# A change to a kernel

A Trainium2 kernel in raw Bass. Each change is traced through the code before it is run; then its result is given, and at the end why.

## The inputs

From the reference program:

~~~python
D_MODEL = 1024
BATCH = 1
SEQ = 256
DEPTH = 2
GRID_W = 64
CTX_LEN = 256
HEAD_DIM = 64
A_HEADS = (D_MODEL // HEAD_DIM) // 2
A_KV_HEADS = 2
A_WIDTH = A_HEADS * HEAD_DIM
B_HEADS = (D_MODEL // HEAD_DIM) // 2
B_WIDTH = B_HEADS * HEAD_DIM
DECAY_LORA = 64
ICLR_LORA = 64
GATE_LORA = 128
C_HEADS = D_MODEL // HEAD_DIM
C_KV_HEADS = 4
C_WIDTH = C_HEADS * HEAD_DIM
WINDOW = 128
Q_BLOCK = 128
D_FF = 2816
N_MOD = 9
ROPE_THETA = 10000.0
EPS = 1e-6
GN_EPS = 64e-5
NEG_BIG = -1e30
A_COLS = A_WIDTH + 2 * A_KV_HEADS * HEAD_DIM
A_SPLITS = (A_WIDTH, A_WIDTH + A_KV_HEADS * HEAD_DIM)
RWKV_COLS = 3 * B_WIDTH + 2 * DECAY_LORA + 2 * ICLR_LORA + GATE_LORA
RWKV_SPLITS = (B_WIDTH, 2 * B_WIDTH, 3 * B_WIDTH, 3 * B_WIDTH + 2 * DECAY_LORA,
               3 * B_WIDTH + 2 * DECAY_LORA + 2 * ICLR_LORA)
EVEN_COLS = A_COLS + RWKV_COLS
ODD_COLS = C_WIDTH + 2 * C_KV_HEADS * HEAD_DIM
ODD_SPLITS = (C_WIDTH, C_WIDTH + C_KV_HEADS * HEAD_DIM)
ATTN_QBLOCK = 128
def setup_inputs(seed=0):
    out = dict(first_inputs(seed))
    for name, value in second_inputs(seed + 1).items():
        if name != "x":
            out[name + "_2"] = value
    return out
def setup_inputs(seed=0):
    import zlib
    import numpy as np
    out = dict(_drawn_inputs(seed))
    spreads = {}
    factors = {'q_gain': 8.0,
     'k_gain': 8.0,
     'rwkv_w2': 4.206,
     'rwkv_k_k': 6.811,
     'rwkv_k_a': 4.948,
     'rwkv_gn_w': 8.0,
     'rwkv_gn_b': 8.0,
     'sink': 8.0,
     'l0_norm_2': 5.519,
     'l0_b_mod_2': 3.897,
     'l0_mla_q_norm_2': 8.0,
     'l0_mla_w_uq_2': 4.408,
     'l0_mla_kv_norm_2': 8.0,
     'l0_mlstm_conv_b_2': 64.0,
     'l0_mlstm_b_i_2': 63.922,
     'l0_mlstm_norm_2': 6.803,
     'l1_norm_2': 3.949,
     'l1_b_mod_2': 4.035,
     'l1_gla_norm_2': 8.0,
     'l1_na_rpb_2': 8.0}
    for name, (base, spread) in spreads.items():
        noise = np.random.default_rng([zlib.crc32(name.encode()), seed]).standard_normal(out[name].shape)
        drawn = base * np.exp(spread * noise) if base else spread * noise
        out[name] = __import__('jax').numpy.asarray(drawn.astype(out[name].dtype))
    for name, factor in factors.items():
        out[name] = (out[name] * factor).astype(out[name].dtype)
    return out
~~~

## The kernel

This version passes the check below. Parts that the changes do not touch are left out, as marked.

~~~python
from contextlib import ExitStack
import numpy as np
import concourse.bass as bass
from concourse import mybir
F32 = mybir.dt.float32
ALU = mybir.AluOpType
ACT = mybir.ActivationFunctionType
AX = mybir.AxisListType
P = 128
D = 1024
KT = D // P
TC = 256
T = 2 * TC
TT = T // P
DFF = 2816
FT = DFF // P
GRID_W = 64
HD = 64
# ... lines 19 to 24 left out
CHUNK = 64
NCH = T // CHUNK
BLOCK_LEVELS = (2, 4, 8, 16, 32)
CTX, LAT, ALL = (0, TC), (TC, T), (0, T)
VECS = [("c", 16), ("c2", 16), ("bmod0", 72), ("bmod1", 72), ("bm0", 24), ("bm1", 24), ("qgain", 1), ("kgain", 1), ("mu", 30), ("w0", 8), ("a0", 8),
        ("kk", 4), ("ka", 4), ("rk", 4), ("gnw", 4), ("gnb", 4), ("sink", 16), ("fgain", 8),
        ("n0", 8), ("qn", 3), ("kvn", 2), ("cw", 24), ("cb", 8), ("bi", 1), ("bf", 1), ("mn", 4),
        ("n1", 8), ("bg", 4), ("gln", 4), ("fn", 8)]
CONSTS = [("ident", P), ("ones", P), ("blk", P), ("rot", P), ("rotm", P), ("ident64", 64), ("sel_i", 64),
          ("sel_f", 64), ("mu", 7 * P), ("ml", 7 * P), ("su", P), ("sl", P), ("iu", P), ("il", P),
          ("nu", P), ("nl", P), ("cosa", TC), ("sina", TC), ("cosme", TC), ("sinme", TC), ("cosmo", TC),
          ("sinmo", TC), ("cosmk", TC), ("sinmk", TC), ("wmask", 2 * TC), ("namask", 2 * TC), ("reset", T), ("padkeys", 1)]
SMALL = [("w2", 512), ("a2", 512), ("g2", 512), ("wg", 256)]
# ... lines 38 to 57 left out
GAIN_NORMS = [("fgain", 0, 6), ("fn", 4, 9)]
FFNS = [(ALL, 2 * KT), (ALL, 8 * KT), (ALL, 72 + 2 * KT), (LAT, 72 + 8 * KT)]
LINEARS = [("even_in", 21, 1), ("odd_in", 12, 4), ("l0_in", 30, 6), ("l1_in", 29, 7)]
# ... lines 61 to 63 left out
def linear_copies_before(p, who):
    return 2 + sum((n + 1 - who) // 2 for _, n, _ in LINEARS[:p])
# ... lines 66 to 73 left out
def units_before(a):
    return sum(len(attention_units(which)) for which in ATTENTIONS[:a])
def build(nc, xin, ctx2, stream_k, stream_f, vecs, consts, small, nabias, out):
    VO, NV = offsets(VECS)
    CO, NCST = offsets(CONSTS)
    SO, NS = offsets(SMALL)
    with ExitStack() as ctx:
        def sb(name, shape):
            return ctx.enter_context(nc.sbuf_tensor(name, shape, F32))
        def sem(name):
            return ctx.enter_context(nc.semaphore(name))
        X = sb("residual_stream", [P, KT, T])
# ... lines 86 to 91 stand in the diff
        smallw = sb("small_weights", [P, NS])
# ... lines 93 to 99 stand in the diff
        pb = [ctx.enter_context(nc.psum_tensor(f"bank{i}", [P, 512], F32)) for i in range(8)]
        def V(name, i=0, n=1):
            return vec[:, VO[name][0] + i:VO[name][0] + i + n]
        def C(name, i=0, n=None):
            o, w = CO[name]
            return cst[:, o + i:o + i + (w if n is None else n)]
        def S(name, p0, p1, i, n):
            o = SO[name][0]
            return smallw[p0:p1, o + i:o + i + n]
        def tiles(ap, n=P):
            return ap.rearrange("p (a n) -> p a n", n=n)
        def over(ap, n):
            return ap.unsqueeze(1).to_broadcast([ap.shape[0], n, ap.shape[1]])
        def along(ap, n):
            return ap.unsqueeze(2).to_broadcast([ap.shape[0], ap.shape[1], n])
# ... lines 115 to 155 left out
        def setup_vector(dve):
# ... lines 157 to 164 left out
            dve.tensor_scalar(omka[:, :], V("ka", 0, 4), -1.0, 1.0, ALU.mult, ALU.add)
            dve.tensor_tensor(mu_rest[:, :], V("mu", 0, 15), V("mu", 15, 15), ALU.add)
            dve.drain()
            dve.tensor_scalar(mu_rest[:, :], mu_rest[:, :], -1.0, 1.0, ALU.mult, ALU.add)
        def mods_scalar(act):
            act.activation(conds[:, :, :].rearrange("p c k -> p (c k)"), V("c", 0, 4 * KT), ACT.Silu).then_inc(conds_ready, 1)
# ... lines 171 to 181 left out
        def mods_vector(dve, b, done):
            lo, hi = MOD_BATCHES[b]
            dve.wait_ge(slab_done, done)
            dve.tensor_tensor(MODS[:, lo:hi, :], pb[7][:, 0:2 * (hi - lo)].rearrange("p (m s) -> p m s", s=2),
                              along(V("bmod0", lo, hi - lo), 2), ALU.add)
            dve.drain()
            for q in range(lo // KT, hi // KT):
                group = MODS[:, q * KT:(q + 1) * KT, :]
                if q in MOD_SCALES:
                    dve.tensor_scalar(group, group, 1.0, None, ALU.add)
                    if MOD_SCALES[q] is not None:
                        dve.drain()
                        dve.tensor_tensor(group, group, along(V(MOD_SCALES[q], 0, KT), 2), ALU.mult)
# ... lines 195 to 198 left out
        def square_tiles(act, cols, x_ready, x0):
            a, b = cols
            for kt in range(KT):
                if x_ready is not None:
                    act.wait_ge(x_ready, x0 + kt)
                act.activation(SQ[:, kt, a:b], X[:, kt, a:b], ACT.Square).then_inc(squared, 1)
        def root(act, cols, bank, place):
            a, b = cols
            act.wait_ge(summed, place + 1)
            act.activation(WORK[:, 0, a:b], pb[bank][:, a:b], ACT.Sqrt, bias=epsb[:, 0:1], scale=1.0 / D)\
               .then_inc(rooted, 1)
        def norm_scalar(act, n, x_ready=None, x0=0):
            cols, shift, scale, bank, place = NORMS[n]
            square_tiles(act, cols, x_ready, x0)
            root(act, cols, bank, place)
            act.wait_ge(mods_ready, (1, 2, 2, 3, 3, 4, 4, 5)[n])
            for kt in range(KT):
                act.wait_ge(scaled, place * KT + kt + 1)
                for s, p, q in segments(cols):
                    ins = act.activation(H[:, kt, p:q], H[:, kt, p:q], ACT.Identity,
                                         bias=MODS[:, shift + kt, s:s + 1], scale=MODS[:, scale + kt, s:s + 1])
                ins.then_inc(modulated, 1)
        def sum_squares(pe, cols, bank, place):
            a, b = cols
            for kt in range(KT):
                pe.wait_ge(squared, place * KT + kt + 1)
                mm = pe.matmul(pb[bank][:, a:b], C("ones"), SQ[:, kt, a:b], start=kt == 0, stop=kt == KT - 1)
# ... lines 226 to 228 left out
        def norm_vector(dve, n):
            (a, b), _, _, bank, place = NORMS[n]
# ... lines 231 to 235 left out
        def gain_norm_scalar(act, g, x_ready, x0):
            _, bank, place = GAIN_NORMS[g]
            square_tiles(act, LAT, x_ready, x0)
# ... lines 239 to 241 left out
        def gain_norm_vector(dve, g):
# ... lines 243 to 247 left out
            for kt in range(KT):
                dve.scalar_tensor_tensor(out=X[:, kt, a:b], in0=X[:, kt, a:b], scalar=V(gain, kt),
# ... lines 250 to 268 left out
        def linear_copies(eng, copy, p, who):
            stage, n, _ = LINEARS[p]
# ... lines 271 to 281 left out
        def linear_scalar(act, p):
            linear_copies(act, lambda d, s: act.activation(d, s, ACT.Copy), p, 0)
# ... lines 284 to 287 left out
        def add_tiles(dve, cols, gate, slabs_each, n0, bank0, added):
            with dve.Fori(0, KT // 4) as i:
                for k in range(4):
                    dve.wait_ge(slab_done, i * (4 * slabs_each) + (n0 + slabs_each * (k + 1)))
                    for s, p, q in segments(cols):
                        x = X[:, bass.ds(i * 4 + k, 1), p:q].rearrange("p o t -> p (o t)")
                        g = MODS[:, bass.ds(i * 4 + (gate + k), 1), s:s + 1].rearrange("p o t -> p (o t)")
                        ins = dve.scalar_tensor_tensor(out=x, in0=pb[bank0 + k][:, p:q], scalar=g, in1=x,
                                                       op0=ALU.mult, op1=ALU.add)
                    ins.then_inc(added, 1)
# ... lines 298 to 389 left out
        PROBS = WORK[:, 24:27, :]
        def attend_tensor(pe, a):
# ... lines 392 to 396 left out
            for it in range(n + 3):
                if it < n:
                    pairs, nk, _, _ = attention_operands(which, *units[it])
# ... lines 400 to 415 left out
                if 0 <= u < n:
                    _, nk, _, ch = attention_operands(which, *units[u])
# ... lines 418 to 425 left out
        def attend_vector(dve, a):
# ... lines 427 to 431 left out
            for it in range(n + 4):
                if it < n:
                    t, b, qt = units[it]
                    nk = attention_operands(which, t, b, qt)[1]
                    sc, st = score_bank[it % 3], stat[:, it % 3, :]
# ... lines 437 to 441 left out
                    if which == "na":
                        bias = WORK[:, 0:8, :].rearrange("p a (b k) -> p (a b) k", k=TC)[:, it, :]
                        dve.tensor_tensor(sc[:, TC:T], sc[:, TC:T], bias, ALU.add)
                        dve.drain()
                    ins = dve.tensor_reduce(st[:, 0:1], sc[:, 0:nk], AX.X, ALU.max, negate=True)
                    if which == "odd":
                        dve.drain()
                        sink = V("sink", 8 * (t // 4) + 4 * b + t % 4)
                        ins = dve.scalar_tensor_tensor(out=st[:, 0:1], in0=sink, scalar=-1.0, in1=st[:, 0:1],
                                                       op0=ALU.mult, op1=ALU.min)
                        if qt == 3:
                            dve.drain()
                            ins = dve.tensor_scalar(st[:, 0:1], st[:, 0:1], 0.0, None, ALU.min)
                    ins.then_inc(max_ready, 1)
                u = it - 1
                if 0 <= u < n:
                    nk = attention_operands(which, *units[u])[1]
                    st, probs = stat[:, u % 3, :], PROBS[:, u % 3, 0:nk]
# ... lines 460 to 469 left out
                    dve.tensor_scalar(probs, probs, st[:, 3:4], None, ALU.mult).then_inc(probs_scaled, 1)
# ... lines 471 to 478 left out
        def attend_scalar(act, a):
# ... lines 480 to 482 left out
            for it in range(n + 2):
                if it < n:
                    t, b, qt = units[it]
                    nk = attention_operands(which, t, b, qt)[1]
                    st = stat[:, it % 3, :]
# ... lines 488 to 494 left out
                    act.activation(PROBS[:, it % 3, 0:nk], score_bank[it % 3][:, 0:nk], ACT.Exp, bias=st[:, 0:1],
                                   accum_out=st[:, 1:2]).then_inc(probs_ready, 1)
                u = it - 2
                if 0 <= u < n:
# ... lines 499 to 502 left out
                    act.activation(WORK[:, 22 + u % 2, 0:nk], pb[2 + u % 2][:, 0:nk], ACT.Copy)\
# ... lines 504 to 512 left out
        def rotate(dve, jobs, scale, scratch, turned):
            for i, (x, bank, cos, sin) in enumerate(jobs):
                tmp = scratch[:, i, :]
                dve.scalar_tensor_tensor(out=tmp[:, 0:TC], in0=x[:, TC:T], scalar=scale, in1=C(cos), op0=ALU.mult,
                                         op1=ALU.mult)
                dve.wait_ge(turned, i + 1)
                dve.scalar_tensor_tensor(out=tmp[:, TC:T], in0=bank[:, TC:T], scalar=scale, in1=C(sin), op0=ALU.mult,
                                         op1=ALU.mult)
            dve.drain()
            for i, (x, _, _, _) in enumerate(jobs):
                dve.tensor_tensor(x[:, TC:T], scratch[:, i, 0:TC], scratch[:, i, TC:T], ALU.add)
        def turn_values(pe, src, n, bank0):
            for tt in range(TT):
                for j in range(n):
                    mm = pe.transpose(pb[bank0 + tt][:, j * P:(j + 1) * P], src[:, j, tt * P:(tt + 1) * P], C("ident"))
            return mm
        def even_heads_scalar(act):
# ... lines 530 to 533 left out
            for i in range(5):
                act.wait_ge(qk_summed, i + 1)
                act.activation(WORK[:, i, :], pb[i][:, :], ACT.Sqrt, bias=epsb[:, 1:2] if i < 4 else epsb[:, 0:1],
                               scale=1.0 if i < 4 else 1.0 / HD).then_inc(qk_rooted, 1)
            act.wait_ge(values_turned, 1)
            act.activation(WORK[:, 12:16, 0:P], tiles(pb[5][:, :]), ACT.Copy).then_inc(values_ready, 1)
        def even_heads_tensor(pe):
            all_copied(pe, 0, 0)
            all_copied(pe, 0, 1)
            for i in range(5):
                pe.wait_ge(qk_squared, i + 1)
                pe.matmul(pb[i][:, :], C("blk"), WORK[:, i, :], start=True, stop=True).then_inc(qk_summed, 1)
            for tt in range(TT):
                mm = pe.transpose(pb[5][:, tt * P:(tt + 1) * P], BIG[:, 5, tt * P:(tt + 1) * P], C("ident"))
            mm.then_inc(values_turned, 1)
            for i in range(5):
                pe.wait_ge(qk_normed, i + 1)
                pe.matmul(pb[i][:, TC:T], C("rot"), BIG[:, i, TC:T], start=True, stop=True).then_inc(qk_turned, 1)
        def even_heads_vector(dve):
            for i in range(5):
# ... lines 554 to 556 left out
                dve.scalar_tensor_tensor(out=BIG[:, i, :], in0=BIG[:, i, :], scalar=V("qgain" if i < 4 else "kgain"),
# ... lines 558 to 561 left out
        def odd_heads_tensor(pe):
            all_copied(pe, 1, 0)
            all_copied(pe, 1, 1)
            for i in range(8):
                pe.matmul(pb[i][:, TC:T], C("rot"), BIG[:, i, TC:T], start=True, stop=True).then_inc(q_turned, 1)
            pe.wait_ge(q_rotated, 1)
            for i in range(2):
                pe.matmul(pb[i][:, TC:T], C("rot"), BIG[:, 8 + i, TC:T], start=True, stop=True).then_inc(k_turned, 1)
# ... lines 570 to 576 left out
        def odd_heads_scalar(act):
            act.wait_ge(values_turned, 2)
            for tt in range(TT):
                ins = act.activation(WORK[:, 12 + tt, 0:2 * P], pb[2 + tt][:, 0:2 * P], ACT.Copy)
            ins.then_inc(values_ready, 1)
        UP0 = SLAB_AT["mla_up"][0]
        def mla_heads_scalar(act):
# ... lines 584 to 587 left out
            for i, n in enumerate((3, 2)):
                act.wait_ge(low_summed, i + 1)
                act.activation(WORK[:, 5 + i, :], pb[i][:, :], ACT.Sqrt, bias=epsb[:, 0:1], scale=1.0 / (n * P))\
                   .then_inc(low_rooted, 1)
            act.wait_ge(low_normed, 5)
            for h in range(8):
                act.wait_ge(slab_done, UP0 + h // 2 + 1)
                act.activation(WORK[:, h, :], pb[h][:, :], ACT.Copy, scale=96 ** -0.5).then_inc(q_copied, 1)
            act.wait_ge(slab_done, UP0 + 5)
            for t in range(4):
                act.activation(WORK[:, 8 + t, :], pb[t][:, :], ACT.Copy).then_inc(k_copied, 1)
            act.wait_ge(values_turned, 3)
            for tt in range(TT):
                ins = act.activation(WORK[:, 12 + tt, :], pb[4 + tt][:, :], ACT.Copy)
            ins.then_inc(values_ready, 1)
        def mla_heads_tensor(pe):
            all_copied(pe, 2, 0)
            all_copied(pe, 2, 1)
            for i in range(5):
                bank, first, last = (0, 0, 2) if i < 3 else (1, 3, 4)
                pe.wait_ge(low_squared, i + 1)
                mm = pe.matmul(pb[bank][:, :], C("ones"), WORK[:, i, :], start=i == first, stop=i == last)
# ... lines 610 to 629 left out
            for h in range(8):
                pe.wait_ge(*((k_copied, h + 1) if h < 4 else (v_copied, h - 3)))
                pe.matmul(pb[h][:, TC:T], C("rotm"), WORK[:, h, TC:T], start=True, stop=True).then_inc(mq_turned, 1)
            pe.wait_ge(mq_rotated, 1)
            pe.matmul(pb[0][:, TC:T], C("rotm"), BIG[:, 29, TC:T], start=True, stop=True).then_inc(mk_turned, 1)
            turn_values(pe, WORK[:, 16:20, :], 4, 4).then_inc(values_turned, 1)
        def mla_heads_vector(dve):
# ... lines 637 to 640 left out
            for i in range(5):
                dve.scalar_tensor_tensor(out=BIG[:, i, :], in0=BIG[:, i, :], scalar=V("qn", i) if i < 3 else V("kvn", i - 3),
# ... lines 643 to 659 left out
        def na_heads_scalar(act):
            all_copied(act, 3, 1)
            act.drain()
            for i in (0, 1, 8, 9, 10, 11):
                ins = act.activation(BIG[:, i, TC:T], BIG[:, i, TC:T], ACT.Copy, scale=HD ** -0.5)
            ins.then_inc(heads_ready, 1)
            act.wait_ge(values_turned, 4)
            for tt in range(TT):
                ins = act.activation(WORK[:, 12 + tt, :], pb[tt][:, :], ACT.Copy)
            ins.then_inc(values_ready, 1)
        def add_neighbours(dve, jobs):
            for x, y, before, after in jobs:
                for a, b in (CTX, LAT):
                    dve.scalar_tensor_tensor(out=y[:, a + 1:b], in0=x[:, a:b - 1], scalar=before, in1=y[:, a + 1:b],
                                             op0=ALU.mult, op1=ALU.add)
            dve.drain()
            for x, y, before, after in jobs:
                for a, b in (CTX, LAT):
                    dve.scalar_tensor_tensor(out=y[:, a:b - 1], in0=x[:, a + 1:b], scalar=after, in1=y[:, a:b - 1],
                                             op0=ALU.mult, op1=ALU.add)
            dve.drain()
        R_, K_, V_, WL, AL, GL = 5, 9, 13, 17, 18, 19
        KK = BIG[:, 0:4, :]
        EIT, FF = BIG[:, 20:24, :], BIG[:, 24:28, :]
# ... lines 684 to 690 stand in the diff
        kk_squared, kk_summed, kk_rooted, kk_ready = (sem(f"removal_key_{x}") for x in ("squared", "summed", "rms", "ready"))
        v_turned = sem("rwkv_values_transposed")
        lora_ready, rates_ready = sem("decay_and_rate_products"), sem("decay_and_rate_ready")
        decay_summed, decays_ready = sem("log_decays_summed"), sem("decays_ready")
        factors_ready = sem("alpha_beta_kappa_rho_ready")
        factors_turned, factors_by_token = sem("factors_transposed"), sem("factors_by_token_ready")
        within_ready, triangles_ready = sem("alpha_beta_products"), sem("triangles_masked")
        t_started, level_masked = sem("inverse_started"), sem("level_mask_applied")
        x_ready, x_copied = sem("off_block_product_ready"), sem("off_block_product_copied")
        z_ready, t_updated = sem("inverse_update_ready"), sem("inverse_updated")
        mixes_ready, mixes_masked = sem("kappa_rho_products"), sem("kappa_rho_masked")
        kv_ready, rhs_ready = sem("kappa_alpha_values_ready"), sem("right_sides_ready")
        solved, solved_copied = sem("right_sides_solved"), sem("solutions_copied")
        group_ready, group_added, inputs_copied = sem("group_products"), sem("group_added"), sem("state_inputs_copied")
        step_ready, state_ready = sem("state_products"), sem("state_ready")
        def wkv_features_vector(dve):
            all_copied(dve, 0, 0)
            for i in range(15):
# ... lines 709 to 711 left out
                add_neighbours(dve, [(x, y, V("mu", i), V("mu", 15 + i))])
            for j in range(4):
                dve.tensor_scalar(KK[:, j, :], BIG[:, K_ + j, :], V("kk", j), None, ALU.mult)
# ... lines 715 to 718 left out
            for j in range(4):
                dve.wait_ge(kk_rooted, j + 1)
                dve.reciprocal(WORK[:, 8 + j, :], WORK[:, 8 + j, :])
            dve.drain()
            for j in range(4):
                dve.tensor_tensor(KK[:, j, :], KK[:, j, :], WORK[:, 8 + j, :], ALU.mult)
            dve.drain().then_inc(kk_ready, 1)
        def wkv_features_scalar(act):
            act.wait_ge(shifted, 1)
            for j in range(4):
                act.activation(WORK[:, 8 + j, :], KK[:, j, :], ACT.Square).then_inc(kk_squared, 1)
            act.activation(BIG[:, WL, :], BIG[:, WL, :], ACT.Tanh)
            act.activation(BIG[:, GL, :], BIG[:, GL, :], ACT.Sigmoid).then_inc(ranks_ready, 1)
            for j in range(4):
                act.wait_ge(kk_summed, j + 1)
                act.activation(WORK[:, 8 + j, :], pb[j][:, :], ACT.Sqrt, bias=epsb[:, 0:1]).then_inc(kk_rooted, 1)
        def wkv_features_tensor(pe):
            pe.wait_ge(shifted, 1)
            turn_values(pe, BIG[:, V_:V_ + 4, :], 4, 4).then_inc(v_turned, 1)
            for j in range(4):
                pe.wait_ge(kk_squared, j + 1)
                pe.matmul(pb[j][:, :], C("blk"), WORK[:, 8 + j, :], start=True, stop=True).then_inc(kk_summed, 1)
        NLEV = 2 * len(BLOCK_LEVELS)
        def chunk_order(d):
            return list(range(NCH)) if d == 0 else [3, 2, 1, 0, 7, 6, 5, 4]
        def heads_of(j):
            return [(hb, slice(HD * hb, HD * hb + HD), slice(j * P + hb * HD, j * P + hb * HD + HD)) for hb in (0, 1)]
        def tok(i):
# ... lines 747 to 761 stand in the diff
                                o = slice(j * HD, (j + 1) * HD)
                                cc = slice(c * HD, (c + 1) * HD)
                                mm = pe.matmul(pb[hb][rows, o], st[rows, j, :], RR[rows, j, cc], start=True, stop=True)
                                if s < NCH - 1:
# ... lines 766 to 776 stand in the diff
            for i, x in enumerate((AL_, BE_, KA_)):
                for tt in range(TT):
                    mm = pe.transpose(pb[i][:, tok(tt)], x[:, tok(tt)], C("ident"))
            mm.then_inc(factors_turned, 1)
            for hb, rows, _ in heads_of(j):
                for tt in range(TT):
                    pe.matmul(pb[4 + hb][:, tok(tt)], BE_[rows, tok(tt)], AL_[rows, tok(tt)], start=True, stop=True)
                for tt in range(TT):
                    mm = pe.matmul(pb[6 + hb][:, tok(tt)], AL_[rows, tok(tt)], BE_[rows, tok(tt)], start=True, stop=True)
            mm.then_inc(within_ready, 1)
            pe.wait_ge(factors_by_token, g + 1)
            pe.wait_ge(t_started, g + 1)
            for li in range(len(BLOCK_LEVELS)):
                for hb in range(2):
                    q = NLEV * g + 2 * li + hb
                    pe.wait_ge(level_masked, q + 1)
                    if li:
                        pe.wait_ge(t_updated, q - 1)
# ... lines 795 to 800 stand in the diff
                    for tt in range(TT):
                        pe.matmul(pb[2 + hb][:, tok(tt)], TTI[hb][:, tok(tt)], XS[hb][:, tok(tt)], start=True, stop=True)
                    for tt in range(TT):
                        mm = pe.matmul(pb[4 + hb][:, tok(tt)], XS[hb][:, tok(tt)], TTI[hb][:, tok(tt)], start=True,
                                       stop=True)
                    mm.then_inc(z_ready, 1)
            pe.wait_ge(t_updated, NLEV * (g + 1))
            for hb, rows, _ in heads_of(j):
                for tt in range(TT):
                    pe.matmul(pb[hb][:, tok(tt)], KA_[rows, tok(tt)], AL_[rows, tok(tt)], start=True, stop=True)
                for tt in range(TT):
                    pe.matmul(pb[2 + hb][:, tok(tt)], KA_[rows, tok(tt)], RR[rows, j, tok(tt)], start=True, stop=True)
                for tt in range(TT):
# ... lines 814 to 819 stand in the diff
                                   stop=True)
            mm.then_inc(kv_ready, 1)
            pe.wait_ge(rhs_ready, g + 1)
            for hb in range(2):
                for tt in range(TT):
                    mm = pe.matmul(pb[hb][:, tok(tt)], TTI[hb][:, tok(tt)], TI[hb][:, tok(tt)], start=True, stop=True)
            mm.then_inc(solved, 1)
            pe.wait_ge(solved_copied, g + 1)
            for hb, rows, ch in heads_of(j):
                gh = tiles(NGH[hb])
                for tt in range(TT):
                    pe.matmul(pb[2][rows, tok(tt)], gh[:, tt, 0:HD], MT[hb][:, tok(tt)], start=True, stop=True)
                for tt in range(TT):
                    pe.matmul(pb[3][rows, tok(tt)], VTOK[:, tt, ch], XS[hb][:, tok(tt)], start=True, stop=False)
                    pe.matmul(pb[3][rows, tok(tt)], gh[:, tt, HD:P], MT[hb][:, tok(tt)], start=False, stop=True)
                for half in range(2):
                    tr = slice(HD * half, HD * half + HD)
                    for tt in range(TT):
                        o = slice(tt * HD, (tt + 1) * HD)
                        hc = slice(tt * P + HD * hb, tt * P + HD * hb + HD)
                        pe.matmul(pb[4 + 2 * half][rows, o], gh[tr, tt, 0:HD], TOK[tr, 1, hc], start=True, stop=True)
                        pe.matmul(pb[5 + 2 * half][rows, o], TOK[tr, 2, hc], VTOK[tr, tt, ch], start=True, stop=False)
                        mm = pe.matmul(pb[5 + 2 * half][rows, o], TOK[tr, 1, hc], gh[tr, tt, HD:P], start=False, stop=True)
# ... lines 843 to 864 stand in the diff
                act.wait_ge(kv_ready, g + 1)
                for hb in range(2):
                    ins = act.activation(tiles(TI[hb])[:, :, HD:P], tiles(pb[6 + hb][:, 0:TT * HD], HD), ACT.Copy)
                ins.then_inc(rhs_ready, 1)
                act.wait_ge(solved, g + 1)
                for hb in range(2):
                    ins = act.activation(NGH[hb], pb[hb][:, :], ACT.Copy, scale=-1.0)
                ins.then_inc(solved_copied, 1)
                act.wait_ge(group_ready, g + 1)
                for half in range(2):
                    f = FF[:, j, :].rearrange("p (t h v) -> p t h v", h=2, v=HD)[:, :, half, :]
# ... lines 876 to 881 stand in the diff
                    mask = C("mu" if g < 4 else "ml", LEVELS.index(b) * P, P)
                    for hb in range(2):
                        if li:
# ... lines 885 to 898 stand in the diff
                    else:
                        dve.wait_ge(step_ready, (NCH - 1) * d + s)
                        for hb in range(2):
                            rows = slice(HD * hb, HD * hb + HD)
                            if s < NCH - 1:
                                dve.tensor_tensor(st[rows, :, :], FF[rows, :, cc], tiles(pb[2 + hb][rows, 0:4 * HD], HD),
                                                  ALU.add)
                            y = H[rows, 4:8, cc]
                            dve.tensor_tensor(y, y, tiles(pb[hb][rows, 0:4 * HD], HD), ALU.add)
                        if s < NCH - 1:
# ... lines 909 to 935 stand in the diff
                dve.tensor_tensor(tiles(TI[hb]), tiles(pb[6 + hb][:, :]), over(one, TT), ALU.mult)
            dve.drain().then_inc(triangles_ready, 1)
            for hb in range(2):
                dve.tensor_tensor(tiles(TTI[hb]), tiles(MT[hb]), over(one_t, TT), ALU.mult)
            dve.drain()
            for hb in range(2):
# ... lines 942 to 952 stand in the diff
                dve.tensor_tensor(tiles(XS[hb]), tiles(pb[2 + hb][:, :]), over(incl, TT), ALU.mult)
                ins = dve.tensor_tensor(tiles(MT[hb]), tiles(pb[4 + hb][:, :]), over(incl, TT), ALU.mult)
            ins.then_inc(mixes_masked, 1)
            dve.wait_ge(group_ready, g + 1)
            dve.tensor_tensor(RR[:, j, :], RR[:, j, :], pb[2][:, :], ALU.add)
            if d == 0:
                dve.tensor_copy(H[:, 4 + j, :], pb[3][:, :])
            else:
                dve.tensor_tensor(H[:, 4 + j, :], H[:, 4 + j, :], pb[3][:, :], ALU.add)
            for half in range(2):
                e = EIT[:, j, :].rearrange("p (t h k) -> p t h k", h=2, k=HD)[:, :, half, :]
                dve.tensor_tensor(e, tiles(pb[4 + 2 * half][:, 0:TT * HD], HD), over(C("ident64"), TT), ALU.add)
        y_summed, y_centred, y_squared = sem("output_summed"), sem("output_centred"), sem("output_squared")
        var_summed, y_rooted = sem("output_squares_summed"), sem("output_deviation_ready")
        bonus_summed, out_gate_ready = sem("bonus_summed"), sem("output_gate_ready")
        def wkv_readout_tensor(pe):
            pe.wait_ge(state_ready, 2 * NCH)
            for j in range(4):
                pe.matmul(pb[j][:, :], C("blk"), H[:, 4 + j, :], start=True, stop=True).then_inc(y_summed, 1)
            for j in range(4):
                mm = pe.matmul(pb[4 + j][:, :], S("g2", 0, P, j * P, P), BIG[:, GL, :], start=True, stop=True)
            mm.then_inc(out_gate_ready, 1)
            for j in range(4):
                pe.wait_ge(y_squared, j + 1)
                pe.matmul(pb[j][:, :], C("blk"), WORK[:, j, :], start=True, stop=True).then_inc(var_summed, 1)
            for j in range(4):
                pe.wait_ge(y_rooted, j + 1)
                pe.matmul(pb[j][:, :], C("blk"), WORK[:, 4 + j, :], start=True, stop=True).then_inc(bonus_summed, 1)
        def wkv_readout_scalar(act):
# ... lines 982 to 984 left out
            for j in range(4):
                act.wait_ge(var_summed, j + 1)
                act.activation(WORK[:, j, :], pb[j][:, :], ACT.Sqrt, bias=epsb[:, 2:3], scale=1.0 / HD)\
                   .then_inc(y_rooted, 1)
        def wkv_readout_vector(dve):
            for j in range(4):
                dve.scalar_tensor_tensor(out=WORK[:, 4 + j, :], in0=BIG[:, R_ + j, :], scalar=V("rk", j),
                                         in1=BIG[:, K_ + j, :], op0=ALU.mult, op1=ALU.mult)
# ... lines 993 to 999 left out
            for j in range(4):
                dve.scalar_tensor_tensor(out=H[:, 4 + j, :], in0=H[:, 4 + j, :], scalar=V("gnw", j), in1=WORK[:, j, :],
# ... lines 1002 to 1007 left out
            for j in range(4):
                dve.scalar_tensor_tensor(out=H[:, 4 + j, :], in0=H[:, 4 + j, :], scalar=V("gnb", j), in1=WORK[:, j, :],
# ... lines 1010 to 1015 left out
        MVTOK = WORK[:, 0:4, :]
        ROWS = 64
        IGR, LFR, BCR, MMR, AR, RBR = (WORK[0:ROWS, 4 + i, :] for i in range(6))
        ACOL = WORK[:, 10, 0:TT * ROWS].rearrange("p (t r) -> p t r", r=ROWS)
        TMP1, LOGS, RD = WORK[0:ROWS, 11, :], WORK[0:ROWS, 12, :], WORK[:, 13, :]
        WGT = [WORK[:, 14:18, :], WORK[:, 22:26, :]]
# ... lines 1022 to 1044 left out
        def mlstm_vector(dve):
            all_copied(dve, 2, 0)
            for i in range(8):
                dve.tensor_scalar(WORK[:, 20 + i, :], BIG[:, 5 + i, :], V("cw", 8 + i), V("cb", i), ALU.mult, ALU.add)
            dve.drain()
            add_neighbours(dve, [(BIG[:, 5 + i, :], WORK[:, 20 + i, :], V("cw", i), V("cw", 16 + i)) for i in range(8)])
# ... lines 1051 to 1055 left out
            dve.tensor_tensor(LFR, LFR, LOGS, ALU.subtract)
# ... lines 1057 to 1070 left out
            dve.tensor_tensor(AR, IGR, BCR, ALU.subtract)
            dve.tensor_tensor(RBR, BCR, MMR, ALU.subtract)
            dve.wait_ge(conv_silu, 8)
            for d in range(2):
                dve.tensor_copy(SELROW[:, 4 * d:4 * d + 4, :], along(C("ident", 32 * d, 4)[0:ROWS, :], P))
            dve.drain().then_inc(stabilised, 1)
            for u in range(len(UNITS) + 1):
                if u < len(UNITS):
                    d, h = UNITS[u]
                    dve.wait_ge(rows_spread, u + 1)
                    dve.tensor_tensor(tiles(RD), tiles(pb[0][:, :]), over(C("nu" if d == 0 else "nl"), TT), ALU.add)\
# ... lines 1082 to 1084 left out
                    for si in range(TT):
                        for a, b in [[si, si + 1]] + later_runs(d, si):
                            w = WGT[u % 2][:, si, a * P:b * P]
                            ins = dve.scalar_tensor_tensor(out=w, in0=pb[2 + si][:, a * P:b * P], scalar=P ** -0.5, in1=w,
                                                           op0=ALU.mult, op1=ALU.mult)
                    ins.then_inc(weights_ready, 1)
# ... lines 1091 to 1104 left out
        def mlstm_scalar(act):
# ... lines 1106 to 1109 left out
            act.activation(IGR, pb[4][0:ROWS, :], ACT.Identity, bias=vec[0:ROWS, VO["bi"][0]:VO["bi"][0] + 1])
            act.activation(TMP1, pb[5][0:ROWS, :], ACT.Abs, bias=vec[0:ROWS, VO["bf"][0]:VO["bf"][0] + 1])\
# ... lines 1112 to 1115 left out
            act.activation(LOGS, TMP1, ACT.Ln, bias=1.0).then_inc(gates_logged, 1)
            act.wait_ge(mv_turned, 1)
            for tt in range(TT):
                ins = act.activation(MVTOK[:, tt, :], pb[tt][:, :], ACT.Copy)
            ins.then_inc(mv_ready, 1)
            act.wait_ge(acol_turned, 1)
            act.activation(ACOL, tiles(pb[0][:, 0:TT * ROWS], ROWS), ACT.Copy).then_inc(acol_ready, 1)
            act.drain()
            for u in range(len(UNITS) + 1):
                if u < len(UNITS):
# ... lines 1126 to 1132 left out
                    for si in range(TT):
                        s = slice(si * P, (si + 1) * P)
                        ins = act.activation(WGT[u % 2][:, si, s], RD[:, s], ACT.Exp, bias=ACOL[:, si, row:row + 1])
                        for a, b in later_runs(d, si):
                            ins = act.activation(WGT[u % 2][:, si, a * P:b * P], pb[0][:, a * P:b * P], ACT.Exp,
                                                 bias=ACOL[:, si, row:row + 1])
                    ins.then_inc(exps_ready, 1)
# ... lines 1140 to 1142 left out
        def mlstm_tensor(pe):
            pe.wait_ge(conv_ready, 1)
            pe.matmul(pb[4][0:ROWS, :], C("sel_i"), BIG[:, 29, :], start=True, stop=True)
            pe.matmul(pb[5][0:ROWS, :], C("sel_f"), BIG[:, 29, :], start=True, stop=True).then_inc(gates_summed, 1)
# ... lines 1147 to 1149 left out
            for tt in range(TT):
                mm = pe.transpose(pb[0][:, tt * ROWS:(tt + 1) * ROWS], AR[:, tt * P:(tt + 1) * P],
                                  C("ident")[0:ROWS, 0:ROWS])
# ... lines 1153 to 1185 left out
        def readout_scalar(act, k):
# ... lines 1187 to 1190 left out
            for i in range(KT):
                ins = act.activation(BIG[:, z0 + i, a:b], BIG[:, z0 + i, a:b], ACT.Silu)
            ins.then_inc(gates_ready, 1)
# ... lines 1194 to 1200 left out
        def readout_tensor(pe, k):
            a, b = READOUTS[k][3]
            for h in range(4):
                pe.wait_ge(out_squared, 4 * k + h + 1)
                pe.matmul(pb[h][:, a:b], C("ones"), WORK[:, h, a:b], start=True, stop=True).then_inc(out_summed, 1)
# ... lines 1206 to 1224 left out
        GVTOK = WORK[:, 0:4, :]
# ... lines 1226 to 1228 left out
        PART = WORK[:, 13:17, :]
# ... lines 1230 to 1240 left out
        def gla_tensor(pe):
# ... lines 1242 to 1244 left out
            def forget(g):
                low = slice(32 * (g // 2), 32 * (g // 2) + 16)
                pe.matmul(pb[7][:, :], S("wg", low.start, low.stop, g % 2 * P, P), BIG[low, 28, :], start=True, stop=True)\
                  .then_inc(forget_ready, 1)
            def pairs(u):
# ... lines 1250 to 1256 left out
                for li in range(len(LEVELS) + 1):
                    if u and li % 2 == 0:
                        pe.wait_ge(pairs_read, 4 * (u - 1) + li // 2 + 1)
# ... lines 1260 to 1295 left out
        def gla_scalar(act):
            act.wait_ge(gv_turned, 1)
            for tt in range(TT):
                ins = act.activation(GVTOK[:, tt, :], pb[tt][:, :], ACT.Copy)
            ins.then_inc(gv_ready, 1)
            def log_gate(g):
# ... lines 1302 to 1308 left out
                act.activation(TMP2, TMP2, ACT.Ln, bias=1.0).then_inc(forget_logged, 1)
            def decays(g):
                act.wait_ge(spans_ready, g + 1)
                act.activation(QC2[g % 2], QC2[g % 2], ACT.Exp, scale=1.0 / 16)
                act.activation(QL2[g % 2], QL2[g % 2], ACT.Exp, scale=1.0 / 16).then_inc(spans_exp, 1)
            def far(u):
                act.wait_ge(far_summed, u + 1)
                act.activation(CTXA2[u % 2], pb[5][:, :], ACT.Copy)
                act.activation(FAR2[u % 2], pb[4][:, 0:P], ACT.Copy).then_inc(far_ready, 1)
# ... lines 1318 to 1325 left out
        def gla_vector(dve):
# ... lines 1327 to 1367 left out
            def near(u):
                mask = lambda li: C("mu" if u < 4 else "ml", li * P, P)
                dve.drain()
                for li in range(len(LEVELS) + 1):
                    if li % 2 == 0:
                        dve.wait_ge(pairs_ready, 4 * u + li // 2 + 1)
                    m = mask(li) if li < len(LEVELS) else C("ident")
                    o = (li % 2) * TC
                    ins = dve.tensor_tensor(tiles(PART[:, li // 2, o:o + TC]), tiles(pb[li // 2][:, o:o + TC]), over(m, 2),
                                            ALU.mult)
                    if li % 2:
                        ins.then_inc(pairs_read, 1)
# ... lines 1380 to 1385 left out
                dve.tensor_tensor(NEAR2[u % 2], PART[:, 0, 0:TC], PART[:, 0, TC:T], ALU.add).then_inc(near_ready, 1)
# ... lines 1387 to 1404 left out
        def _(pe):
# ... lines 1406 to 1445 left out
        def _(dve):
# ... lines 1447 to 1485 left out
        def _(act):
# ... lines 1487 to 1523 left out
        def _(pool):
# ... lines 1525 to 1529 left out
        def _(sp):
# ... lines 1531 to 1568 left out
            sp.dma_start(out, X[:, :, TC:T]).then_inc(stored, 16)
# ... lines 1570 to 1618 left out
def lay_out(a):
# ... lines 1620 to 1693 left out
    bias = a["l1_na_rpb_2"][:, k // GRID_W - q // GRID_W + 7, np.clip(k % GRID_W - q % GRID_W + 15, 0, 30)]
    bias = np.stack([bias[2 * t + b, (qt - 2) * P:(qt - 1) * P] for t, b, qt in attention_units("na")], 1)
# ... lines 1696 to 1713 left out
~~~

## The check

Each version is built for the chip and then run in the instruction-level simulator with its race detector on. The run must end, and the outputs must be finite and agree with the reference within bounds. A version can fail by a data race, a semaphore race, a deadlock, NaN or inf, wrong values, a read of memory that it has not written, or a refusal by the build. The simulator fills memory that was never written with NaN and refuses most reads of bytes that still belong to an earlier tile.

## Change 1, to the kernel above

~~~diff
--- before.py
+++ after.py
@@ -86,6 +86,7 @@
         H = sb("mixer_io", [P, KT, T])
         BIG = sb("projections", [P, 30, T])
         WORK = sb("work", [P, 28, T])
+        SPARE = sb("spare_tiles", [P, 2, T])
         ring = sb("weight_ring", [P, RING, D])
         vec = sb("vectors", [P, NV])
         cst = sb("constants", [P, NCST])
@@ -93,7 +94,7 @@
         MODS = sb("modulation", [P, 192, 2])
         conds = sb("silu_conditions", [P, 2, 2 * KT])
         stat = sb("row_statistics", [P, 3, 5])
-        wstat = sb("wkv_vectors", [P, 4, NCH])
+        wstat = sb("wkv_vectors", [P, 2, 4, NCH])
         omka = sb("one_minus_ka", [P, 4])
         mu_rest = sb("one_minus_mus", [P, 15])
         epsb = sb("epsilons", [P, 4])
@@ -684,7 +685,9 @@
         RR = WORK[:, 0:4, :]
         VTOK = WORK[:, 4:8, :]
         TOK = WORK[:, 8:11, :]
-        SIG, CUM, AA, EX, AL_, BE_, KA_ = (WORK[:, 11 + i, :] for i in range(7))
+        SIG, CUM, AA, EX = (WORK[:, 11 + i, :] for i in range(4))
+        FACTORS = [[WORK[:, 15 + i, :] for i in range(3)], [SPARE[:, 0, :], SPARE[:, 1, :], BIG[:, 4, :]]]
+        STATE = [tiles(WORK[:, 18 + i, 0:4 * HD], HD) for i in range(2)]
         MT, MB, TI, TTI, XS = ([WORK[:, 18 + 5 * hb + i, :] for hb in range(2)] for i in range(5))
         NGH = [BIG[:, 28 + hb, :] for hb in range(2)]
         shifted, ranks_ready = sem("tokens_shifted"), sem("low_ranks_ready")
@@ -747,15 +750,14 @@
             return slice(i * P, (i + 1) * P)
         def wkv_tensor(pe):
             pe.wait_ge(ranks_ready, 1)
-            pe.wait_ge(kk_rooted, 4)
+            pe.wait_ge(kk_ready, 1)
+            wkv_low_ranks(pe, 0)
             for d in range(2):
-                if d:
-                    pe.wait_ge(state_ready, NCH)
                 for j in range(4):
                     wkv_group_tensor(pe, d, j, 4 * d + j)
                 for s, c in enumerate(chunk_order(d)):
                     if s:
-                        st = tiles(WORK[:, 11 + (s - 1) % 2, 0:4 * HD], HD)
+                        st = STATE[(s - 1) % 2]
                         pe.wait_ge(state_ready, NCH * d + s)
                         for j in range(4):
                             for hb, rows, _ in heads_of(j):
@@ -766,11 +768,13 @@
                                     mm = pe.matmul(pb[2 + hb][rows, o], EIT[rows, j, cc], st[rows, j, :], start=True,
                                                    stop=True)
                         mm.then_inc(step_ready, 1)
+        def wkv_low_ranks(pe, g):
+            low, j = slice(HD * (g // 4), HD * (g // 4) + HD), g % 4
+            pe.matmul(pb[6][:, :], S("w2", low.start, low.stop, j * P, P), BIG[low, WL, :], start=True, stop=True)
+            pe.matmul(pb[7][:, :], S("a2", low.start, low.stop, j * P, P), BIG[low, AL, :], start=True, stop=True)\
+              .then_inc(lora_ready, 1)
         def wkv_group_tensor(pe, d, j, g):
-            low = slice(HD * d, HD * d + HD)
-            pe.matmul(pb[0][:, :], S("w2", HD * d, HD * d + HD, j * P, P), BIG[low, WL, :], start=True, stop=True)
-            pe.matmul(pb[1][:, :], S("a2", HD * d, HD * d + HD, j * P, P), BIG[low, AL, :], start=True, stop=True)\
-              .then_inc(lora_ready, 1)
+            AL_, BE_, KA_ = FACTORS[g % 2]
             pe.wait_ge(factors_ready, g + 1)
             if g:
                 pe.wait_ge(inputs_copied, g)
@@ -795,6 +799,8 @@
                     for tt in range(TT):
                         mm = pe.matmul(pb[hb][:, tok(tt)], MB[hb][:, tok(tt)], TI[hb][:, tok(tt)], start=True, stop=True)
                     mm.then_inc(x_ready, 1)
+                if li == 0 and g < 7:
+                    wkv_low_ranks(pe, g + 1)
                 for hb in range(2):
                     q = NLEV * g + 2 * li + hb
                     pe.wait_ge(x_copied, q + 1)
@@ -814,6 +820,8 @@
                     mm = pe.matmul(pb[4 + hb][:, tok(tt)], BE_[rows, tok(tt)], RR[rows, j, tok(tt)], start=True, stop=True)
             mm.then_inc(mixes_ready, 1)
             pe.wait_ge(mixes_masked, g + 1)
+            if g < 7:
+                pe.wait_ge(rates_ready, g + 2)
             for hb, _, ch in heads_of(j):
                 for tt in range(TT):
                     mm = pe.matmul(pb[6 + hb][:, tt * HD:(tt + 1) * HD], MB[hb][:, tok(tt)], VTOK[:, tt, ch], start=True,
@@ -843,22 +851,32 @@
             mm.then_inc(group_ready, 1)
         def wkv_scalar(act):
             act.wait_ge(kk_ready, 1)
-            for g in range(8):
-                d, j = g // 4, g % 4
+            def rates(g):
                 act.wait_ge(lora_ready, g + 1)
-                act.activation(SIG, pb[0][:, :], ACT.Sigmoid, bias=V("w0", 4 * d + j))
-                act.activation(AA, pb[1][:, :], ACT.Sigmoid, bias=V("a0", 4 * d + j)).then_inc(rates_ready, 1)
+                act.activation(SIG, pb[6][:, :], ACT.Sigmoid, bias=V("w0", g))
+                act.activation(AA, pb[7][:, :], ACT.Sigmoid, bias=V("a0", g)).then_inc(rates_ready, 1)
+            def decays(g):
+                AL_, _, KA_ = FACTORS[g % 2]
                 act.wait_ge(decay_summed, g + 1)
                 act.activation(AL_, SIG, ACT.Exp, scale=-DECAY_C)
                 act.activation(EX, CUM, ACT.Exp, scale=-DECAY_C)
                 act.activation(KA_, CUM, ACT.Exp, scale=DECAY_C).then_inc(decays_ready, 1)
+            rates(0)
+            decays(0)
+            for g in range(8):
+                j = g % 4
                 act.wait_ge(factors_turned, g + 1)
                 for i in range(3):
                     ins = act.activation(TOK[:, i, :], pb[i][:, :], ACT.Copy)
                 ins.then_inc(factors_by_token, 1)
-                for q in range(NLEV * g, NLEV * (g + 1)):
-                    act.wait_ge(x_ready, q + 1)
-                    act.activation(XS[q % 2], pb[q % 2][:, :], ACT.Copy).then_inc(x_copied, 1)
+                for li in range(len(BLOCK_LEVELS)):
+                    for hb in range(2):
+                        act.wait_ge(x_ready, NLEV * g + 2 * li + hb + 1)
+                        act.activation(XS[hb], pb[hb][:, :], ACT.Copy).then_inc(x_copied, 1)
+                    if g < 7 and li == 0:
+                        rates(g + 1)
+                    if g < 7 and li == 2:
+                        decays(g + 1)
                 act.wait_ge(t_updated, NLEV * (g + 1))
                 for hb in range(2):
                     act.activation(tiles(TI[hb])[:, :, 0:HD], tiles(TOK[:, 0, :])[:, :, HD * hb:HD * hb + HD], ACT.Copy)
@@ -876,6 +894,7 @@
                     ins = act.activation(f, tiles(pb[5 + 2 * half][:, 0:TT * HD], HD), ACT.Copy)
                 ins.then_inc(inputs_copied, 1)
         def wkv_gpsimd(pool):
+            wkv_factors(pool, 0)
             for g in range(8):
                 pool.wait_ge(triangles_ready, g + 1)
                 for li, b in enumerate(BLOCK_LEVELS):
@@ -885,14 +904,38 @@
                             pool.wait_ge(x_ready, NLEV * g + 2 * li + hb - 1)
                         pool.tensor_tensor(tiles(MB[hb]), tiles(MT[hb]), over(mask, TT), ALU.mult)\
                             .then_inc(level_masked, 1)
+                if g < 7:
+                    wkv_factors(pool, g + 1)
+        def wkv_factors(pool, g):
+            d, j = g // 4, g % 4
+            AL_, BE_, KA_ = FACTORS[g % 2]
+            if g == 0:
+                pool.wait_ge(kk_ready, 1)
+            pool.wait_ge(rates_ready, g + 1)
+            pool.tensor_tensor(BE_, KK[:, j, :], AA, ALU.mult)
+            pool.drain()
+            pool.tensor_scalar(AA, AA, V("ka", j), omka[:, j:j + 1], ALU.mult, ALU.add)
+            pool.drain()
+            pool.tensor_tensor(AA, AA, BIG[:, K_ + j, :], ALU.mult)
+            pool.drain()
+            pool.wait_ge(decays_ready, g + 1)
+            pool.tensor_tensor(AL_, AL_, KK[:, j, :], ALU.mult)
+            pool.tensor_tensor(BE_, BE_, KA_, ALU.mult)
+            pool.drain()
+            pool.tensor_tensor(KA_, KA_, AA, ALU.mult)
+            pool.tensor_copy(wstat[:, d, j, :], EX[:, (CHUNK - 1 if d == 0 else 0)::CHUNK])
+            if g == 4:
+                pool.wait_ge(state_ready, NCH)
+            pool.tensor_tensor(RR[:, j, :], BIG[:, R_ + j, :], EX, ALU.mult).then_inc(factors_ready, 1)
         def wkv_vector(dve):
+            wkv_decay_sums(dve, 0)
             for d in range(2):
                 for j in range(4):
                     wkv_group_vector(dve, d, j, 4 * d + j)
                 for s, c in enumerate(chunk_order(d)):
-                    st = tiles(WORK[:, 11 + s % 2, 0:4 * HD], HD)
+                    st = STATE[s % 2]
                     cc = slice(c * HD, (c + 1) * HD)
-                    decay = along(wstat[:, :, c:c + 1].rearrange("p j o -> p (j o)"), HD)
+                    decay = along(wstat[:, d, :, c:c + 1].rearrange("p j o -> p (j o)"), HD)
                     if s == 0:
                         dve.wait_ge(inputs_copied, 4 * d + 4)
                         dve.tensor_tensor(st, FF[:, :, cc], decay, ALU.mult)
@@ -909,27 +952,15 @@
                             dve.drain()
                             dve.tensor_tensor(st, st, decay, ALU.mult)
                     dve.drain().then_inc(state_ready, 1)
+        def wkv_decay_sums(dve, g):
+            step = 1 if g < 4 else -1
+            dve.wait_ge(rates_ready, g + 1)
+            dve.tensor_tensor_scan(CUM[:, ::step], C("reset"), SIG[:, ::step], 0.0, ALU.mult, ALU.add)
+            dve.drain()
+            dve.tensor_tensor(SIG, CUM, SIG, ALU.subtract).then_inc(decay_summed, 1)
         def wkv_group_vector(dve, d, j, g):
             strict, incl = C("su" if d == 0 else "sl"), C("iu" if d == 0 else "il")
             one, one_t = (C("ml", 0, P), C("mu", 0, P)) if d == 0 else (C("mu", 0, P), C("ml", 0, P))
-            step = 1 if d == 0 else -1
-            dve.wait_ge(rates_ready, g + 1)
-            dve.tensor_tensor_scan(CUM[:, ::step], C("reset"), SIG[:, ::step], 0.0, ALU.mult, ALU.add)
-            dve.drain()
-            dve.tensor_tensor(SIG, CUM, SIG, ALU.subtract).then_inc(decay_summed, 1)
-            dve.tensor_tensor(BE_, KK[:, j, :], AA, ALU.mult)
-            dve.drain()
-            dve.tensor_scalar(AA, AA, V("ka", j), omka[:, j:j + 1], ALU.mult, ALU.add)
-            dve.drain()
-            dve.tensor_tensor(AA, AA, BIG[:, K_ + j, :], ALU.mult)
-            dve.drain()
-            dve.wait_ge(decays_ready, g + 1)
-            dve.tensor_tensor(RR[:, j, :], BIG[:, R_ + j, :], EX, ALU.mult)
-            dve.tensor_copy(wstat[:, j, :], EX[:, (CHUNK - 1 if d == 0 else 0)::CHUNK])
-            dve.tensor_tensor(AL_, AL_, KK[:, j, :], ALU.mult)
-            dve.tensor_tensor(BE_, BE_, KA_, ALU.mult)
-            dve.drain()
-            dve.tensor_tensor(KA_, KA_, AA, ALU.mult).then_inc(factors_ready, 1)
             dve.wait_ge(within_ready, g + 1)
             for hb in range(2):
                 dve.tensor_tensor(tiles(MT[hb]), tiles(pb[4 + hb][:, :]), over(strict, TT), ALU.mult)
@@ -942,11 +973,13 @@
                 for x in (TI[hb], TTI[hb]):
                     dve.tensor_tensor(tiles(x), over(C("ident"), TT), tiles(x), ALU.subtract)
             dve.drain().then_inc(t_started, 1)
-            for q in range(NLEV * g, NLEV * (g + 1)):
-                hb = q % 2
-                dve.wait_ge(z_ready, q + 1)
-                dve.tensor_tensor(TI[hb], TI[hb], pb[2 + hb][:, :], ALU.subtract)
-                dve.tensor_tensor(TTI[hb], TTI[hb], pb[4 + hb][:, :], ALU.subtract).then_inc(t_updated, 1)
+            for li in range(len(BLOCK_LEVELS)):
+                for hb in range(2):
+                    dve.wait_ge(z_ready, NLEV * g + 2 * li + hb + 1)
+                    dve.tensor_tensor(TI[hb], TI[hb], pb[2 + hb][:, :], ALU.subtract)
+                    dve.tensor_tensor(TTI[hb], TTI[hb], pb[4 + hb][:, :], ALU.subtract).then_inc(t_updated, 1)
+                if g < 7 and li == 1:
+                    wkv_decay_sums(dve, g + 1)
             dve.wait_ge(mixes_ready, g + 1)
             for hb in range(2):
                 dve.tensor_tensor(tiles(MB[hb]), tiles(pb[hb][:, :]), over(strict, TT), ALU.mult)
~~~

### Trace

1. Hunks in order.
- `SPARE` adds [128, 2, 512] F32. `wstat` gains a direction axis.
- `FACTORS` double-buffers AL_/BE_/KA_: WORK 15-17, then SPARE 0, SPARE 1 and BIG 4. `STATE` moves from WORK 11/12 to WORK 18/19.
- `wkv_tensor`: waits `kk_ready` instead of `kk_rooted`, issues `wkv_low_ranks(pe, 0)`, and drops `state_ready, NCH` at d=1.
- The low-rank products move from banks 0/1 to 6/7 and are issued one group ahead, after the first level's products. A wait on `rates_ready, g + 2` is added before the writes to banks 6/7.
- ACT: `rates(g + 1)` after level 0, `decays(g + 1)` after level 2.
- Pool: takes the factor arithmetic and now increments `factors_ready`.
- DVE: keeps the scans in `wkv_decay_sums`, called after level 1, and loses the factor arithmetic.

2. Space. In bytes per partition: X and H 32768, BIG 61440, WORK 57344, SPARE 4096, smallw 7168, cst 6977·4 = 27908, vec 391·4 = 1564, MODS 1536, and the small ones (128+60+256+16+60+16) 536. The sum is 194360. The Trainium skill's SBUF page leaves about 208 KiB after the descriptor scratch, so about 18,500 remain for the ring at 4096 per slot. `RING` is in omitted lines: 4 slots fit at 210744, 5 would not. This stays open and carries no verdict.

3. Start, g=0. PE waits `kk_ready` 1 and writes banks 6/7. `turn_values(..., 4, 4)` last wrote banks 4-7. The ACT code of that phase is fully printed and does not copy them; the DVE lines that may are left out, and `dve.drain().then_inc(kk_ready, 1)` ends that DVE function. ACT has read banks 0-3 before `kk_rooted`, and DVE waits for `kk_rooted` 4 before `kk_ready`. WORK 11, a root tile, is also released by that drain. Nothing is wrong in the printed part.

4. Are the Pool operands legal and written? `BE_ = KK * AA`, then the drains, `tensor_scalar` with `V("ka", j)` and `omka`, and BIG K_+j: all SBUF F32, no PSUM. AA comes with `rates_ready`. AL_, EX and KA_ come with `decays_ready, g + 1`. `KA_` is read by `BE_ * KA_` and rewritten only after a drain. `wstat[:, d, j, :]` receives 8 elements from `EX[..., ::CHUNK]`. The last instruction carries `factors_ready`, and each Q7 core finishes its earlier shares first. Sound.

5. Can the single-buffered SIG, AA, CUM and EX be overwritten too early? For g=0, ACT reaches `rates(1)` after `factors_turned` 1 and `x_ready` 2. PE got there through `factors_ready` 1, so Pool has read AA and EX for group 0. DVE writes CUM for group 1 after `rates_ready` 2, which follows ACT's `decays(0)`. FACTORS[1] is written by `decays(1)` and was never in use before. For g=1, `decays(2)` rewrites FACTORS[0] after `x_ready` of group 1, past all PE reads of group 0. Closed.

6. Low ranks into banks 6/7 during group g: DVE reads banks 6/7 for `TI` before `triangles_ready`, and PE has waited `t_started, g + 1`. ACT reads them before `rates_ready` g+2, which PE awaits before the `pb[6 + hb]` value products. Closed.

7. Deadlock at g=4? Pool waits `state_ready` 8. DVE reaches that after group 3 and eight steps, which need PE's group 3 and its steps. PE's group 3 needs `rates_ready` 5, from `lora_ready` 5 issued at group 3, level 0. `decays(4)` needs `decay_summed` 5, from DVE after level 1. Nothing there needs Pool's `factors_ready` 5. No cycle.

8. STATE in WORK 18/19 (MT[0], MB[0]). DVE writes at s=0 after `inputs_copied` 4d+4, hence after `group_ready`, when PE is past MT and MB. Group 4 rewrites MT[0] after `within_ready` 5, which PE issues after its steps; Pool's MB[0] follows `triangles_ready` 5. The removed d=1 wait on `state_ready, NCH` is replaced through Pool's wait before `factors_ready` 5. Closed.

9. What waits went with the removed DVE block? Before, DVE incremented `factors_ready` for g+1 behind its own reads at the end of group g. That covered PE's reuse of the banks. The end of `wkv_group_vector` is:
`dve.wait_ge(group_ready, g + 1)`
`dve.tensor_tensor(RR[:, j, :], RR[:, j, :], pb[2][:, :], ALU.add)`
then a read of `pb[3]`, then `pb[4]` and `pb[6]` for EIT.

10. By hand, group 0 into 1. PE increments `group_ready` to 1. It enters group 1 with `pe.wait_ge(factors_ready, 2)` and `pe.wait_ge(inputs_copied, 1)`, directly followed by the transposes into `pb[i]`, i = 0..2, and then by matmuls into `pb[4 + hb]` and `pb[6 + hb]`.

11. Does either wait cover DVE's read of bank 2? `factors_ready` 2 comes from Pool. Pool needs `rates_ready` 2, `decays_ready` 2 and its own masks, all reached during the levels of group 0. The only DVE fact behind them is `decay_summed` 2, incremented after level 1 and before `mixes_ready`. `inputs_copied` 1 comes from ACT, which waits `group_ready` 1 and copies banks 5 and 7 only; it waits for nothing from DVE. The last DVE event PE has seen is `mixes_masked` 1, before bank 2 was refilled by `pe.matmul(pb[2][rows, tok(tt)], gh...)`. Hence no edge orders DVE's read of `pb[2]` before the transposes of KA_.

12. Could timing hide it? By the skill's figures ACT's two 256-element copies take roughly 0.7 µs together, while DVE has two 512-element operations and two 256-element ones, about 2 µs. PE can therefore start on group 1's writes, banks 2, 4 and 6 among them, before DVE has finished its closing reads. The Trainium skill's PSUM page makes a TensorE write beside a VectorE read of one bank and quadrant a collision error, so even disjoint columns would not help. The same gap recurs between groups 1-2, 2-3, 4-5, 5-6 and 6-7. After group 3 PE first waits for a `state_ready`, which DVE issues later, so that boundary is covered.

13. Weighing. Tiles, factors, state and semaphore progress hold up; the ring size is unknown. The unordered reuse of banks 2, 4 and 6 at the first group boundary exists on every schedule and is met before any output is compared. Forecast: the race detector reports a PSUM data race between PE's group 1 writes and DVE's closing reads of group 0.

Verdict before the run: it fails with a data race (chance of passing: 4 in 100).

### Result

The version failed with a data race.

~~~text
PsumBankConflict: PSUM bank conflict (core 0): PE WRITE(bank2) and the earlier DVE READ(bank2) both use PSUM bank 2, partitions 0-31, and nothing orders them: the earlier instruction is DVE instruction #364 and engine PE is only synchronized with DVE instructions through #363.
Prior Instruction I-7735 : DVE TensorTensor wait:S[group_products]>=1 out=[dt.float32@work_set:[[14336, 128], [1, 512]]] in=[dt.float32@work_set:[[14336, 128], [1, 512]], dt.float32@bank2_set:[[512, 128], [1, 512]]] op=AluOpType.add 
Current Instruction I-1233 :  PE Matmult out=[dt.float32@bank2_set:[[512, 128], [1, 128]]] in=[dt.float32@constants_set:[[6977, 128], [1, 128]], dt.float32@projections_set+2048:[[15360, 128], [1, 128]]] start_tensor_calc=True stop_tensor_calc=True is_transpose=True tile_size=(128, 128) tile_position=(0, 0) 
~~~

## Trying a fix

Step 11 found it: DVE #364, the `RR` add reading bank2, follows `mixes_masked` (likely #363), the last DVE event PE knows. PE needs a wait behind DVE's closing reads of banks 2, 3, 4 and 6; `group_added`, idle in the printed code, supplies it.

~~~diff
--- before.py
+++ after.py
@@ -779,4 +779,5 @@
             if g:
                 pe.wait_ge(inputs_copied, g)
+                pe.wait_ge(group_added, g)
             for i, x in enumerate((AL_, BE_, KA_)):
                 for tt in range(TT):
@@ -995,5 +996,6 @@
             for half in range(2):
                 e = EIT[:, j, :].rearrange("p (t h k) -> p t h k", h=2, k=HD)[:, :, half, :]
-                dve.tensor_tensor(e, tiles(pb[4 + 2 * half][:, 0:TT * HD], HD), over(C("ident64"), TT), ALU.add)
+                ins = dve.tensor_tensor(e, tiles(pb[4 + 2 * half][:, 0:TT * HD], HD), over(C("ident64"), TT), ALU.add)
+            ins.then_inc(group_added, 1)
         y_summed, y_centred, y_squared = sem("output_summed"), sem("output_centred"), sem("output_squared")
         var_summed, y_rooted = sem("output_squares_summed"), sem("output_deviation_ready")
~~~

DVE increments `group_added` once per group, on its bank 6 read, behind all four banks' reads. PE waits for g before reusing a bank. DVE needs only `group_ready` g+1, already issued, so no cycle arises; increment g+1 follows PE's wait for g. The run reached the simulator, so space fits. The remaining risks are a left-out use of `group_added` and a later race in the factor pipeline. A pass is likely. Chance of passing: 86 in 100.

The patched version passed the check.

The run confirms that the added pair cures the fault and that no second one hid behind it; the patched version was not run on a chip. "closing reads of banks 2, 3, 4 and 6" asks too much: PE rewrites bank 3 only behind `t_started` or a `state_ready`. The "`group_ready` g+1, already issued" is one too high for PE's wait for g: DVE's increment g needs `group_ready` g, which PE issued at the end of the group before. At g=4 Pool's `state_ready` 8 already covers the wait. The transposes into banks 0 and 1 lose their overlap with DVE's closing reads.

## Why change 1 failed

The Trainium skill's PSUM page has the rule: TensorE and VectorE must not access one bank and quadrant at the same time; doing so raises PSUM_COLLISION and can corrupt data. Before the change DVE incremented `factors_ready` for the next group behind its closing reads on the same queue. A chip would be harmed whenever the accesses overlap, and also when the transpose lands first, because the `RR` add would then read the transposed KA_ (not run). Nothing in the changed code prevents either.

The trace in hindsight. Steps 9 to 11 decided it and reached the real cause.

Step 5 is false in "was never in use before": `even_heads_vector` writes `BIG[:, 4, :]` with `kgain`. Its order against this phase rests on left-out lines; the patched version keeps the tile as a factor and passes. The step also credits `decays` with all of FACTORS, but `decays` writes only AL_ and KA_; Pool writes BE_, after its `x_ready` waits, so no race follows.

Step 11 is false in "The only DVE fact behind them is `decay_summed` 2": Pool also waits `triangles_ready` 1, and its last `x_ready` wait, 8, lies behind PE's `t_updated` 6. Its "it waits for nothing from DVE" is wrong as well: ACT waited `t_updated` 10 earlier. All of these precede `mixes_ready`, so the finding stands.

Steps 2 and 3 rested partly on left-out lines; the run settles that the build had space. The patched version also closes the bank 4 and 6 gaps of step 12.

To carry over. When a semaphore's increment moves to another engine, list the old engine's earlier reads and writes, in PSUM and in SBUF, that the increment also ordered, and check that every conflicting access by another engine is still ordered behind them. In PSUM any access by another engine to the same bank and quadrant conflicts.
